# A change to a kernel

A Trainium2 kernel in Tile for eight cores. Each change is traced through the code before it is run; then its result is given, and at the end why.

## The inputs

From the reference program:

~~~python
D_MODEL = 1024
BATCH = 1
SEQ = 1024
DEPTH = 1
GRID_W = 64
CTX_LEN = 256
EPS = 1e-6
ROPE_THETA = 10000.0
Q_BLOCK = 128
BRANCH_WIDTH = D_MODEL // 2
N_BRANCH = 3
DA_HEADS = 4
DA_V_DIM = BRANCH_WIDTH // DA_HEADS
DA_QK_DIM = DA_V_DIM // 2
POOL_WINDOWS = (2, 4, 8, 16)
POOL_GROUPS = 4
POOL_GROUP = BRANCH_WIDTH // POOL_GROUPS
WA_HEAD_DIM = 64
WA_HEADS = BRANCH_WIDTH // WA_HEAD_DIM
WA_KV_HEADS = 2
WA_GROUP = WA_HEADS // WA_KV_HEADS
WA_WINDOW = 128
WA_BLOCK = 128
D_FF = ((8 * D_MODEL + 3 * 256 - 1) // (3 * 256)) * 256
IN_SPLITS = (
    DA_HEADS * 2 * DA_QK_DIM,
    DA_HEADS * 2 * DA_QK_DIM,
    DA_HEADS * DA_V_DIM,
    BRANCH_WIDTH,
    WA_HEADS * WA_HEAD_DIM,
    WA_KV_HEADS * WA_HEAD_DIM,
    WA_KV_HEADS * WA_HEAD_DIM,
    N_BRANCH * D_MODEL,
)
kernel_name = 'hybrid_diffattn_pool_swa_adaln_block'
_drawn_inputs = setup_float32
def setup_float32(seed: int = 0) -> dict:
    key = jax.random.key(0)
    ks = jax.random.split(key, 17)
    def nrm(k, shape, s):
        return jax.random.normal(k, shape, jnp.float32) * s
    return {
        'x': nrm(ks[0], (BATCH, SEQ, D_MODEL), 1.0),
        'c': nrm(ks[1], (BATCH, D_MODEL), 1.0),
        'ctx': nrm(ks[2], (BATCH, CTX_LEN, D_MODEL), 1.0),
        'c_ctx': nrm(ks[3], (D_MODEL,), 1.0),
        'w_ada': nrm(ks[4], (DEPTH, D_MODEL, 6 * D_MODEL), 0.5 * D_MODEL ** -0.5),
        'b_ada': nrm(ks[5], (DEPTH, 6 * D_MODEL), 0.02),
        'norm_g': 1.0 + nrm(ks[6], (DEPTH, 4, D_MODEL), 0.02),
        'w_in': nrm(ks[7], (DEPTH, D_MODEL, IN_WIDTH), D_MODEL ** -0.5),
        'da_lambda': nrm(ks[8], (DEPTH, 4, DA_QK_DIM), 0.1),
        'da_subln_g': 1.0 + nrm(ks[9], (DEPTH, DA_V_DIM), 0.02),
        'pool_w': nrm(ks[10], (DEPTH, POOL_GROUPS, POOL_GROUP, POOL_GROUP), POOL_GROUP ** -0.5),
        'pool_scale': 1.0 + nrm(ks[11], (DEPTH, BRANCH_WIDTH), 0.02),
        'wa_sink': nrm(ks[12], (DEPTH, WA_HEADS), 0.5),
        'w_branch': nrm(ks[13], (DEPTH, N_BRANCH, BRANCH_WIDTH, D_MODEL), BRANCH_WIDTH ** -0.5),
        'w_out': nrm(ks[14], (DEPTH, D_MODEL, D_MODEL), D_MODEL ** -0.5),
        'w_ffn_in': nrm(ks[15], (DEPTH, D_MODEL, 2 * D_FF), D_MODEL ** -0.5),
        'w_ffn_out': nrm(ks[16], (DEPTH, D_FF, D_MODEL), D_FF ** -0.5),
    }
def setup_float32(seed=0):
    import zlib
    import numpy as np
    out = dict(_drawn_inputs(seed))
    spreads = {}
    factors = {'norm_g': 4.145, 'da_lambda': 5.024, 'da_subln_g': 8.0, 'pool_scale': 8.0, 'wa_sink': 8.0}
    for name, (base, spread) in spreads.items():
        noise = np.random.default_rng([zlib.crc32(name.encode()), seed]).standard_normal(out[name].shape)
        drawn = base * np.exp(spread * noise) if base else spread * noise
        out[name] = jnp.asarray(drawn.astype(out[name].dtype))
    for name, factor in factors.items():
        out[name] = (out[name] * factor).astype(out[name].dtype)
    return out
def setup_inputs():
    return {k: jnp.asarray(v).astype(jnp.bfloat16) for k, v in setup_float32(0).items()}
~~~

## The kernel

This version passes the check below. Parts that the changes do not touch are left out, as marked.

~~~python
import math
import numpy as np
import concourse.bass as bass
from concourse import mybir
from concourse.libnrt import (
    PhysicalAddress,
    get_dma_mask_from_physical,
    logical_to_physical_core_id,
)
BF = mybir.dt.bfloat16
F32 = mybir.dt.float32
AL = mybir.AluOpType
AF = mybir.ActivationFunctionType
AX = mybir.AxisListType
POOL = mybir.EngineType.Pool
PE = mybir.EngineType.PE
SP = mybir.EngineType.SP
GROUPS = [list(range(8))]
NEG = -1.0e30
EPS = 1e-6
def input_shard_spec():
    return {
        "w_branch": (None, None, None, "hbm"),
        "w_out": (None, "hbm", None),
        "w_ffn_out": (None, "hbm", None),
        "pool_w": (None, "hbm", None, None),
        "pool_scale": (None, "hbm"),
        "wa_sink": (None, "hbm"),
    }
def _bf16(a):
    import ml_dtypes
    return np.ascontiguousarray(a).astype(ml_dtypes.bfloat16)
def _tables():
    ident = np.eye(128, dtype=np.float32)
    perm = np.zeros((128, 128), np.float32)
# ... lines 36 to 43 left out
    sn = np.sin(ang)[:, p].T.reshape(128, 8, 128)
    rope = np.zeros((8, 128, 2, 2, 128), np.float32)
    q = np.arange(128)[:, None]
    j = np.arange(128)[None, :]
    before = np.where(j >= q, 0.0, NEG)
    after = np.where(j <= q, 0.0, NEG)
    full = np.full((128, 128), NEG)
    mask = np.zeros((8, 128, 2, 2, 128), np.float32)
    pm = np.zeros((8, 128, 2, 2, 256), np.float32)
    ph = np.zeros((8, 16, 2, 256), np.float32)
    for r in range(8):
        pr, s = r // 2, r % 2
        for i, t in enumerate((r, r ^ 1)):
            rope[r, :, 0, i] = cs[:, t]
            rope[r, :, 1, i] = sn[:, t]
            if t % 2 == 0:
                mask[r, :, i, 0] = after
                mask[r, :, i, 1] = full if pr == 0 else before
            else:
                mask[r, :, i, 0] = before
                mask[r, :, i, 1] = full if pr == 3 else after
        for gi in range(2):
            w = (2, 4, 8, 16)[2 * s + gi]
            for o in range(256):
                rel = o ^ (128 * s)
                t = pr * 256 + o
                lo, hi = max(t - w // 2, 0), min(t + w - w // 2, 1024)
                for src in range(lo, hi):
                    k = src - pr * 256
                    v = 1.0 / (hi - lo)
                    if 0 <= k < 256:
                        pm[r, k % 128, (k // 128) ^ s, gi, rel] += v
                    elif k < 0:
                        ph[r, k + 8, gi, rel] += v
                    else:
                        ph[r, 8 + k - 256, gi, rel] += v
                pm[r, o % 128, (o // 128) ^ s, gi, rel] -= 1.0
    return ident, perm, rope.reshape(8, 128, 2, 256), mask.reshape(8, 128, 2, 256), pm, ph
def kernel(tc, ins, outs):
    nc = tc.nc
    with (
        tc.sbuf_pool(name="big", bufs=1) as sb,
        tc.sbuf_pool(name="wk", bufs=2) as wk,
        tc.psum_pool(name="ps", bufs=2) as ps,
        tc.manual_schedule(),
    ):
        _body(tc, nc, ins, outs, sb, wk, ps)
def _peer(arm, rank):
    phys = logical_to_physical_core_id(arm.logical - arm.logical % 8 + rank)
    pa = PhysicalAddress.from_phys(phys)
    mask = get_dma_mask_from_physical(arm.pa.phys, pa.phys)
    return pa, mask
def _body(tc, nc, ins, outs, sb, wk, ps):
    ident_np, perm_np, rope_np, mask_np, pm_np, ph_np = _tables()
    d_ident = nc.inline_tensor(_bf16(ident_np), name="c_ident")
    d_perm = nc.inline_tensor(_bf16(perm_np), name="c_perm")
    d_rope = nc.inline_tensor(_bf16(rope_np), name="c_rope")
    d_mask = nc.inline_tensor(_bf16(mask_np), name="c_mask")
    d_pm = nc.inline_tensor(_bf16(pm_np), name="c_pm")
    d_ph = nc.inline_tensor(_bf16(ph_np), name="c_ph")
    scr = nc.dram_tensor("scr", [16, 128], BF)
    def T(shape, dt, name, pool=sb, **kw):
        return pool.tile(shape, dt, name=name, **kw)
    def pS(name):
        return ps.tile([128, 1024], F32, name=name, tag="S")
    def pW(name, dt=F32):
        return ps.tile([128, 512 if dt == F32 else 1024], dt, name=name, tag="w", bufs=4)
    mod1 = T([128, 8, 2, 2], F32, "mod1")
    mod2 = T([128, 8, 4], F32, "mod2")
    kk = T([128, 4, 3, 320], BF, "kk")
    vv = T([128, 4, 2, 320], BF, "vv")
    vc = T([128, 2, 320], BF, "vc")
    yT = T([128, 2, 2, 6, 128], BF, "yT")
    mixr = T([128, 1024], BF, "mixr")
    h2T = T([128, 2, 8, 128], BF, "h2T")
    ffr = T([128, 1024], BF, "ffr")
    fin = T([128, 1024], BF, "fin")
    gat = nc.dram_tensor("gat", [2, 8, 128, 512], BF)
    ident = T([128, 128], BF, "ident")
    perm = T([128, 128], BF, "perm")
    crow = T([16, 128], BF, "crow")
    rows = T([68, 128], BF, "rows")
# ... lines 126 to 129 left out
    W1 = sb.tile([128, 8, 1408], BF, name="W1", tag="W1")
# ... lines 131 to 133 left out
    Wo = Wbo[:, 6144:10240].rearrange("p (k f) -> p k f", k=4)
    rope = T([128, 2, 256], BF, "rope")
    mask = T([128, 2, 256], BF, "mask")
    pm = T([128, 2, 2, 256], BF, "pm")
    ph = T([16, 2, 256], BF, "ph")
    poolw = T([128, 2, 128], BF, "poolw")
    g13 = T([128, 2, 1024], BF, "g13")
    gsub = T([128, 128], BF, "gsub")
    lamv = T([128, 4, 64], BF, "lamv")
    sink = T([128, 4], BF, "sink")
    CK, CV, CVW, CKW, CU, CQ, CQW = 0, 256, 512, 576, 640, 896, 1152
    w_in = ins["w_in"][0].rearrange("(k p) f -> p k f", p=128)
    w_ada = ins["w_ada"][0].rearrange("(k p) f -> p k f", p=128)
    w_fi = ins["w_ffn_in"][0].rearrange("(k p) f -> p k f", p=128)
    ld = nc.sync.dma_start
    nc.scalar.dma_start(out=crow[0:8, :], in_=ins["c"][0].rearrange("(k p) -> k p", p=128))
    nc.scalar.dma_start(out=crow[8:16, :], in_=ins["c_ctx"].rearrange("(k p) -> k p", p=128))
    pid = nc.sync.partition_id()
    par = pid % 2
    pair = pid // 2
    def load_cols(dst_off, n, base, step):
        ld(out=W1[:, :, dst_off : dst_off + n], in_=w_in[:, :, bass.ds(par * step + base, n)])
    n_after = [0]
    def after(src):
        i = n_after[0]
        n_after[0] += 1
        ld(out=scr[i : i + 1, 0:1], in_=src)
    ld(out=wa1[:], in_=w_ada[:, :, bass.ds(pid * 256, 256)])
    ld(out=ident[:], in_=d_ident[:, :])
    ld(out=xC[0:64, :], in_=ins["ctx"][0, bass.ds(pair * 64, 64), :])
    ld(out=xC[64:72, :], in_=ins["x"][0, bass.ds((pair * 256 + 1016) % 1024, 8), :])
    ld(out=xC[72:80, :], in_=ins["x"][0, bass.ds((pair * 256 + 256) % 1024, 8), :])
    ld(out=xA[:, 0, :], in_=ins["x"][0, bass.ds(pid * 128, 128), :])
    ld(out=xA[:, 1, :], in_=ins["x"][0, bass.ds(pair * 256 + (128 - par * 128), 128), :])
    load_cols(CK, 256, 512, 256)
    ld(out=rows[0:48, :], in_=ins["b_ada"][0].rearrange("(k p) -> k p", p=128))
    ld(out=rows[48:56, :], in_=ins["norm_g"][0, 0].rearrange("(k p) -> k p", p=128))
    ld(out=rows[56:64, :], in_=ins["norm_g"][0, 2].rearrange("(k p) -> k p", p=128))
    ld(out=rows[64:66, :], in_=ins["pool_scale"][0].rearrange("(k p) -> k p", p=128))
    ld(out=rows[66:68, :], in_=ins["pool_scale"][0].rearrange("(k p) -> k p", p=128))
    load_cols(CKW, 64, 2560, 64)
    ld(out=perm[:], in_=d_perm[:, :])
    ld(out=rope[:], in_=d_rope[bass.ds(pid, 1)].rearrange("a p b c -> (a p) b c"))
    load_cols(CV, 256, 1024, 256)
    load_cols(CVW, 64, 2688, 64)
    load_cols(CQ, 256, 0, 256)
    load_cols(CQW, 256, 2048, 256)
    load_cols(CU, 256, 1536, 256)
    ld(out=pm[:], in_=d_pm[bass.ds(pid, 1)].rearrange("a p b c d -> (a p) b c d"))
    ld(out=ph[:], in_=d_ph[bass.ds(pid, 1)].rearrange("a p b c -> (a p) b c"))
    ld(out=poolw[:], in_=ins["pool_w"][0].rearrange("g c d -> c g d"))
    ld(out=lamv[:], in_=ins["da_lambda"].broadcast_to([128, 4, 64]))
    ld(out=sink[:], in_=ins["wa_sink"].broadcast_to([128, 4]))
    ld(out=gsub[:], in_=ins["da_subln_g"].broadcast_to([128, 128]))
    ld(out=mask[:], in_=d_mask[bass.ds(pid, 1)].rearrange("a p b c -> (a p) b c"))
    nhalf = T([128, 1], F32, "nhalf")
    nc.vector.memset(nhalf[:], -0.5)
    zero = T([128, 512], BF, "zero")
    nc.vector.memset(zero[:], 0.0)
    def warm(n):
        pz = pW("pz")
        for _ in range(n):
            nc.tensor.matmul(pz[:], zero[:, 0:128], zero[:], start=True, stop=True)
    def rsqrt(out, ss, scale, eps, rowsq=None, n=128):
        t = T([128, 1], F32, "rs_t", wk, bufs=4)
        if rowsq is None:
            nc.vector.tensor_scalar(out=t[0:n], in0=ss, scalar1=scale, scalar2=eps, op0=AL.mult, op1=AL.add)
        else:
            nc.vector.scalar_tensor_tensor(out=t[0:n], in0=ss, scalar=scale, in1=rowsq, op0=AL.mult, op1=AL.add)
        nc.gpsimd.tensor_tensor(out=out, in0=t[0:n], in1=nhalf[0:n], op=AL.pow)
    with tc.collective(
        replica_groups=GROUPS,
        shared_outs=[mod1[:], mod2[:], kk[:], vv[:], vc[:], yT[:], mixr[:], h2T[:], ffr[:], gat[:, :, :, :]],
        sems=14,
    ) as cc:
        (s_a1, s_a2, s_k, s_v, s_y1, s_yO, s_yP, s_m, s_h, s_f0, s_f1, s_o0, s_o1, _) = cc.sems
        def send_partner(pairs, sem, acq):
            for arm in tc.SwitchCoreId([POOL], n=128):
                pa, m = _peer(arm, (arm.logical % 8) ^ 1)
                for dst, src in pairs:
                    cc.remote_dma(dst, src, remote_sem=sem, pid=pa.pnc, routing_id=pa.rid, dma_engine_mask=m)
            cc.wait_inc(sem, 16 * len(pairs), acquire=acq, expected_ns=1800)
        ct = T([16, 128], F32, "ct")
        nc.scalar.activation(out=ct[:], in_=crow[:], func=AF.Tanh, scale=0.5)
        cs_ = T([16, 128], BF, "cs_")
        nc.vector.scalar_tensor_tensor(out=ct[:], in0=ct[:], scalar=1.0, in1=crow[:], op0=AL.add, op1=AL.mult)
        nc.vector.tensor_scalar_mul(out=cs_[:], in0=ct[:], scalar1=0.5)
        warm(6)
        pc = pW("pc", BF)
        nc.tensor.transpose(pc[:, 0:16], cs_[:], ident[0:16, 0:16])
        sc = T([128, 8, 2], BF, "sc")
        nc.vector.tensor_copy(out=sc[:], in_=pc[:, 0:16].rearrange("p (c k) -> p k c", c=2))
        warm(3)
        pa1 = pW("pa1")
        for i in range(2):
            for k in range(8):
                nc.tensor.matmul(pa1[:, 2 * i : 2 * i + 2], wa1[:, k, i * 128 : i * 128 + 128], sc[:, k, :], start=(k == 0), stop=(k == 7))
        m1 = T([128, 2, 2], F32, "m1")
        nc.vector.tensor_copy(out=m1[:], in_=pa1[:, 0:4].rearrange("p (i c) -> p i c", i=2))
        inc = cc.remote_dma_broadcast_einops(mod1[:], m1[:], remote_sem=s_a1, repeat="R p a c -> S p R a c")
        cc.wait_inc(s_a1, inc, acquire=[mod1[:]])
        warm(4)
        pxs = [pW("px%d" % j, BF) for j in range(4)]
        xns = {}
        rss = {}
        def stats(t):
            n = 128 if t < 2 else 80
            src = xA[:, t, :] if t < 2 else xC[:, :]
            ss = [T([128, 1], F32, "sx%d%d" % (t, i)) for i in range(2)]
            j0 = T([128, 512], BF, "junkh", wk)
            nc.scalar.activation(out=j0[0:n], in_=src[:, 0:512], func=AF.Square, accum_out=ss[0][0:n])
            j1 = T([128, 512], BF, "junkv", wk, bufs=1)
            nc.vector.tensor_tensor_reduce(out=j1[0:n], in0=src[:, 512:1024], in1=src[:, 512:1024], op0=AL.mult, op1=AL.add, scale=1.0, scalar=0.0, accum_out=ss[1][0:n])
            q_ = T([128, 1], F32, "rs_u", wk)
            nc.vector.tensor_scalar(out=q_[0:n], in0=ss[0][0:n], scalar1=1.0 / 1024, scalar2=EPS, op0=AL.mult, op1=AL.add)
            rss[t] = T([128, 1], F32, "rsx%d" % t)
            rsqrt(rss[t][0:n], ss[1][0:n], 1.0 / 1024, 0.0, rowsq=q_[0:n], n=n)
        def scaled(t):
            n = 128 if t < 2 else 80
            src = xA[:, t, :] if t < 2 else xC[:, :]
            xn = T([128, 1024], BF, "xn", wk)
            nc.vector.tensor_scalar_mul(out=xn[0:n], in0=src, scalar1=rss[t][0:n])
            lo = (80, 208, 0)[t]
            for k in range(8):
                nc.tensor.transpose(pxs[k // 2][:, (k % 2) * 336 + lo : (k % 2) * 336 + lo + n], xn[0:n, k * 128 : k * 128 + 128], ident[0:n, 0:n])
        stats(2)
        stats(0)
        scaled(2)
        stats(1)
        scaled(0)
        pr_ = ps.tile([128, 2048], BF, name="pr_", tag="S")
        nc.tensor.transpose(pr_[:, 0:68], rows[:], ident[0:68, 0:68])
        cT = T([128, 68], F32, "cT")
        nc.vector.tensor_copy(out=cT[:], in_=pr_[:, 0:68])
        scaled(1)
        m1v = mod1[:].rearrange("p r a c -> p (r a) c")
        gs = T([128, 8, 2], F32, "gs")
        sh = T([128, 8, 2], F32, "sh")
        def bc(o):
            return cT[:, o : o + 8].unsqueeze(2).broadcast_to([128, 8, 2])
        nc.vector.tensor_add(out=sh[:], in0=m1v[:, 0:8, :], in1=bc(0))
        nc.vector.scalar_tensor_tensor(out=gs[:], in0=m1v[:, 8:16, :], scalar=1.0, in1=bc(8), op0=AL.add, op1=AL.add)
        nc.vector.tensor_mul(out=gs[:], in0=gs[:], in1=bc(48))
        hT = T([128, 8, 336], BF, "hT")
        for j in (0, 2, 1, 3):
            for k in (2 * j, 2 * j + 1):
                for lo, hi, c in ((64, 336, 0), (0, 64, 1)):
                    src = pxs[j][:, (k % 2) * 336 + lo : (k % 2) * 336 + hi]
                    if j in (0, 1):
                        nc.vector.tensor_scalar(out=hT[:, k, lo:hi], in0=src, scalar1=gs[:, k, c : c + 1], scalar2=sh[:, k, c : c + 1], op0=AL.mult, op1=AL.add)
                    else:
                        nc.scalar.activation(out=hT[:, k, lo:hi], in_=src, func=AF.Identity, scale=gs[:, k, c : c + 1], bias=sh[:, k, c : c + 1])
        KO = (0, 1, 4, 5, 2, 3, 6, 7)
        HX = slice(80, 336)
        def roped_a(psrc, dst=None):
            raw = T([128, 256], BF, "raw", wk)
            if dst is None:
                nc.scalar.copy(out=raw[:], in_=psrc[:, 0:256])
            else:
                nc.scalar.copy(out=raw[:], in_=psrc[:, 80:336])
                nc.scalar.copy(out=dst[:, 256:320], in_=psrc[:, 0:64])
            return raw
        def roped_b(dst, raw):
            pp = pW("pp")
            nc.tensor.matmul(pp[:, 0:256], perm[:], raw[:], start=True, stop=True)
            t1 = T([128, 256], BF, "t1", wk)
            nc.vector.tensor_mul(out=t1[:], in0=raw[:], in1=rope[:, 0, :])
            t2 = T([128, 256], BF, "t2", wk)
            nc.vector.tensor_mul(out=t2[:], in0=pp[:, 0:256], in1=rope[:, 1, :])
            nc.vector.tensor_add(out=dst[:, 0:256], in0=t1[:], in1=t2[:])
        todo = []
        def flush():
            while todo:
                roped_b(*todo.pop(0))
        kwd = T([128, 8, 128], BF, "kwd")
        for c in range(2):
            nc.gpsimd.tensor_copy(out=kwd[:, :, c * 64 : c * 64 + 64], in_=W1[:, :, CKW : CKW + 64])
        for h in range(3):
            pk = pW("pk")
            for i, k in enumerate(KO):
                w_ = W1[:, k, CK + h * 128 : CK + h * 128 + 128] if h < 2 else kwd[:, k, :]
                nc.tensor.matmul(pk[:, 0:336], w_, hT[:, k, :], start=(i == 0), stop=(i == 7))
                if i == 3:
                    flush()
            todo.append((kk[:, 0, h, :], roped_a(pk, kk[:, 0, h, :])))
        def slots(arm):
            r = arm.logical % 8
            for d in (1, 2, 3):
                pa, m = _peer(arm, (r + 2 * d) % 8)
                yield (4 - d if r % 2 == 0 else d), dict(pid=pa.pnc, routing_id=pa.rid, dma_engine_mask=m)
        for t in range(3):
            n = 128 if t < 2 else 64
            vlo = (80, 208, 0)[t]
            pv = pW("pv")
            for k in range(8):
                nc.tensor.matmul(pv[0:n, 0:320], hT[:, k, vlo : vlo + n], W1[:, k, CV : CV + 320], start=(k == 0), stop=(k == 7))
                if k == 2:
                    flush()
            if t < 2:
                nc.vector.tensor_copy(out=vv[:, 0, t, :], in_=pv[:, 0:320])
# ... lines 334 to 346 left out
        after(kk[0:1, 0, 2, 0:1])
        ld(out=wa2[:], in_=w_ada[:, :, bass.ds(pid * 512 + 2048, 512)])
        after(vc[0:1, 0, 0:1])
        for b in range(3):
            ld(out=Wg[:, :, b, :], in_=w_in[:, :, bass.ds(par * 512 + (2816 + b * 1024), 512)])
        ld(out=g13[:, 0, :], in_=ins["norm_g"][0, 1:2, :].broadcast_to([128, 1024]))
        ld(out=g13[:, 1, :], in_=ins["norm_g"][0, 3:4, :].broadcast_to([128, 1024]))
# ... lines 354 to 357 left out
        ld(out=Wo, in_=ins["w_out"][0].rearrange("(k p) f -> p k f", p=128))
        fillers = []
        def fill(n=1):
            for _ in range(n):
                if fillers:
                    fillers.pop(0)()
        qT = T([128, 2, 256], BF, "qT")
        qwT = T([128, 2, 256], BF, "qwT")
        u = T([128, 3, 256], BF, "u")
        def q_unit(dst, col):
            pq = pW("pq")
            for k in range(8):
                nc.tensor.matmul(pq[:, 0:256], W1[:, k, col : col + 128], hT[:, k, HX], start=(k == 0), stop=(k == 7))
                if k == 3:
                    flush()
            todo.append((dst, roped_a(pq)))
        def u_unit(t):
            n = 128 if t < 2 else 16
            lo = (80, 208, 64)[t]
            pu = pW("pu")
            for k in range(8):
                nc.tensor.matmul(pu[0:n, 0:256], hT[:, k, lo : lo + n], W1[:, k, CU : CU + 256], start=(k == 0), stop=(k == 7))
                if k == 3:
                    flush()
            nc.scalar.copy(out=u[0:n, t, :], in_=pu[0:n, 0:256])
# ... lines 383 to 391 left out
        def ada2():
            pa2 = pW("pa2")
            for i in range(4):
                for k in range(8):
                    nc.tensor.matmul(pa2[:, i : i + 1], wa2[:, k, i * 128 : i * 128 + 128], sc[:, k, 0:1], start=(k == 0), stop=(k == 7))
            m2 = T([128, 4], F32, "m2")
            nc.vector.tensor_copy(out=m2[:], in_=pa2[:, 0:4])
            inc = cc.remote_dma_broadcast_einops(mod2[:], m2[:], remote_sem=s_a2, repeat="R p a -> S p R a")
            cc.wait_inc(s_a2, inc, acquire=[mod2[:]])
        def ada2_post():
            nc.vector.tensor_add(out=mt[:], in0=mod2[:].rearrange("p r a -> p (r a)"), in1=cT[:, 16:48])
            nc.vector.scalar_tensor_tensor(out=gs2[:], in0=mt[:, 16:24], scalar=1.0, in1=cT[:, 56:64], op0=AL.add, op1=AL.mult)
            nc.vector.tensor_copy(out=mtb[:], in_=mt[:])
        pls = {}
        def pool_unit(gi):
            pp = pW("ppool")
            for t in range(2):
                nc.tensor.matmul(pp[:, 0:256], u[:, t, gi * 128 : gi * 128 + 128], pm[:, t, gi, :], start=(t == 0), stop=False)
            nc.tensor.matmul(pp[:, 0:256], u[0:16, 2, gi * 128 : gi * 128 + 128], ph[:, gi, :], start=False, stop=True)
            pls[gi] = pl = T([128, 256], BF, "pl", wk)
            nc.vector.tensor_copy(out=pl[:], in_=pp[:, 0:256])
        def pool_unit2(gi):
            py = pW("py")
            nc.tensor.matmul(py[:, 0:256], poolw[:, gi, :], pls[gi][:], start=True, stop=True)
            nc.vector.tensor_scalar_mul(
                out=yT[:, 0, :, 2 + gi, :], in0=py[:, 0:256].rearrange("p (t n) -> p t n", t=2), scalar1=cT[:, 64 + gi : 65 + gi]
            )
        def pool_a():
            pool_unit(0)
            pool_unit(1)
            ada2()
            pool_unit2(0)
            pool_unit2(1)
        lp = T([128, 64], F32, "lp")
        ls = T([128, 2], F32, "ls")
        for i in range(2):
            nc.vector.tensor_tensor_reduce(out=lp[:], in0=lamv[:, 2 * i, :], in1=lamv[:, 2 * i + 1, :], op0=AL.mult, op1=AL.add, scale=1.0, scalar=0.0, accum_out=ls[:, i : i + 1])
        le = T([128, 2], F32, "le")
        nc.scalar.activation(out=le[:], in_=ls[:], func=AF.Exp)
        nlam = T([128, 1], F32, "nlam")
        nc.vector.scalar_tensor_tensor(out=nlam[:], in0=le[:, 1:2], scalar=-0.2, in1=le[:, 0:1], op0=AL.add, op1=AL.subtract)
        nsink = T([128, 4], F32, "nsink")
        nc.vector.tensor_scalar_mul(out=nsink[:], in0=sink[:], scalar1=-1.0)
        gT = T([128, 4, 3, 256], BF, "gT")
        def gate_unit(b, dt_):
            def run():
                pg = pW("pg")
                for k in range(8):
                    nc.tensor.matmul(pg[:, 0:256], Wg[:, k, b, dt_ * 128 : dt_ * 128 + 128], hT[:, k, HX], start=(k == 0), stop=(k == 7))
                nc.scalar.activation(out=gT[:, dt_, b, :], in_=pg[:, 0:256], func=AF.Tanh, scale=0.5)
            return run
        gg = T([128, 2, 1024], BF, "gg")
        def gg_unit(i, hf):
            def run():
                c0 = (0, 24)[i]
                pg = pW("pgb")
                for k in range(4):
                    nc.tensor.matmul(pg[:, k * 128 : k * 128 + 128], mtb[:, c0 + hf * 4 + k : c0 + hf * 4 + k + 1].broadcast_to([128, 128]), ident[:], start=True, stop=True)
                nc.vector.tensor_mul(out=gg[:, i, hf * 512 : hf * 512 + 512], in0=pg[:], in1=g13[:, i, hf * 512 : hf * 512 + 512])
            return run
        late = T([128, 2, 1024], F32, "late", tag="e5")
        m01 = late[:, 0, :].rearrange("p (a n) -> p a n", a=4)
        x1 = late[:, 1, :]
        def merge01_unit(dt_):
            def run():
                pmg = pW("pmg")
                for b in range(2):
                    for kt in range(4):
                        nc.tensor.matmul(
                            pmg[:, b * 256 : b * 256 + 256], Wb[:, b, kt, dt_ * 128 : dt_ * 128 + 128],
                            yT[:, kt // 2, :, 2 * b + kt % 2, :], start=(kt == 0), stop=(kt == 3),
                        )
                mm = T([128, 512], F32, "mm", wk)
                nc.vector.scalar_tensor_tensor(out=mm[:], in0=gT[:, dt_, 0:2].rearrange("p b n -> p (b n)"), scalar=1.0, in1=pmg[:], op0=AL.add, op1=AL.mult)
                nc.gpsimd.tensor_add(out=m01[:, dt_, :], in0=mm[:, 0:256], in1=mm[:, 256:512])
            return run
        q_unit(qT[:, 0, :], CQ)
        flush()
        fillers.append(lambda: q_unit(qT[:, 1, :], CQ + 128))
        for h in range(2):
            fillers.append(lambda h=h: q_unit(qwT[:, h, :], CQW + h * 128))
        for t in range(3):
            fillers.append(lambda t=t: u_unit(t))
        fillers.append(pool_a)
        for b in range(3):
            for dt_ in range(4):
                fillers.append(gate_unit(b, dt_))
        fillers.append(ada2_post)
        for i in range(2):
            for hf in range(2):
                fillers.append(gg_unit(i, hf))
        pyts = {}
        class Item:
            pass
        def da_s(it, c):
            t, h = it.t, it.h
            if c == 0:
                it.sums = T([128, 2, 2], F32, "sums", wk)
                it.S, it.C, it.P = {}, {}, {}
            it.S[c], it.C[c] = pS("S%d" % c), pW("C%d" % c)
            q_ = qT[c * 64 : c * 64 + 64, h, t * 128 : t * 128 + 128]
            for j in range(2):
                nc.tensor.matmul(it.S[c][:, j * 512 : j * 512 + 512], q_, kk[c * 64 : c * 64 + 64, 2 * j : 2 * j + 2, h, 0:256], start=True, stop=True)
            nc.tensor.matmul(it.C[c][:, 0:256], q_, kk[c * 64 : c * 64 + 64, :, h, 256:320], start=True, stop=True)
        def da_exp(it, c):
            S, C = it.S[c], it.C[c]
            mx = T([128, 2], F32, "mx2", wk)
            nc.vector.tensor_reduce(out=mx[:, 0:1], in_=S[:], axis=AX.X, op=AL.max)
            nc.vector.tensor_reduce(out=mx[:, 1:2], in_=C[:, 0:256], axis=AX.X, op=AL.max)
            nm = T([128, 1], F32, "nm", wk)
            nc.vector.tensor_scalar(out=nm[:], in0=mx[:, 0:1], scalar1=mx[:, 1:2], scalar2=-0.125, op0=AL.max, op1=AL.mult)
            it.P[c] = P = T([128, 1280], BF, "Pd%d" % c, wk)
            nc.scalar.activation(out=P[:, 0:1024], in_=S[:], func=AF.Exp, bias=nm[:], scale=0.125, accum_out=it.sums[:, 0, c : c + 1])
            nc.scalar.activation(out=P[:, 1024:1280], in_=C[:, 0:256], func=AF.Exp, bias=nm[:], scale=0.125, accum_out=it.sums[:, 1, c : c + 1])
        def da_comb(it):
            it.s01 = s01 = T([128, 2], F32, "s01", wk)
            nc.vector.tensor_add(out=s01[:], in0=it.sums[:, 0, :], in1=it.sums[:, 1, :])
            cf = T([128, 1], F32, "cf", wk)
            nc.vector.reciprocal(out=cf[:], in_=s01[:, 1:2])
            nc.vector.scalar_tensor_tensor(out=cf[:], in0=s01[:, 0:1], scalar=cf[:], in1=nlam[:], op0=AL.mult, op1=AL.mult)
            it.s2 = s2 = T([128, 1], F32, "s2", wk)
            nc.vector.scalar_tensor_tensor(out=s2[:], in0=s01[:, 0:1], scalar=EPS, in1=s01[:, 0:1], op0=AL.mult, op1=AL.mult)
            it.a = T([128, 1280], BF, "a_", wk)
            for lo, hi in ((0, 640), (640, 1280)):
                nc.vector.tensor_scalar_mul(out=it.P[1][:, lo:hi], in0=it.P[1][:, lo:hi], scalar1=cf[:])
                nc.vector.tensor_add(out=it.a[:, lo:hi], in0=it.P[0][:, lo:hi], in1=it.P[1][:, lo:hi])
        def da_t(it):
            it.aT = T([128, 1280], BF, "aT", wk, bufs=1)
            for half in range(2):
                pt = pW("pt", BF)
                for c in range(5):
                    nc.tensor.transpose(pt[:, c * 128 : c * 128 + 128], it.a[:, (half * 5 + c) * 128 : (half * 5 + c) * 128 + 128], ident[:])
                nc.scalar.copy(out=it.aT[:, half * 640 : half * 640 + 640], in_=pt[:, 0:640])
        def da_pv(it):
            t, h = it.t, it.h
            it.po = po = pW("po")
            for c in range(10):
                v_ = vv[:, c // 2, c % 2, h * 128 : h * 128 + 128] if c < 8 else vc[:, c - 8, h * 128 : h * 128 + 128]
                nc.tensor.matmul(po[:, 0:128], it.aT[:, c * 128 : c * 128 + 128], v_, start=(c == 0), stop=(c == 9))
            it.ss = ss = T([128, 1], F32, "ss", wk)
            jk = T([128, 128], BF, "jk", wk)
            nc.scalar.activation(out=jk[:], in_=po[:, 0:128], func=AF.Square, accum_out=ss[:])
        def da_norm(it):
            it.rs = T([128, 1], F32, "rs", wk)
            rsqrt(it.rs[:], it.ss[:], 1.0 / 128, 0.0, rowsq=it.s2[:])
        def da_y(it):
            pyts[it.t, it.h] = pyt = T([128, 128], BF, "pyt%d%d" % (it.t, it.h))
            nc.vector.scalar_tensor_tensor(out=pyt[:], in0=it.po[:, 0:128], scalar=it.rs[:], in1=gsub[:], op0=AL.mult, op1=AL.mult)
        def da_out(t):
            py = pW("pyt", BF)
            for h in range(2):
                nc.tensor.transpose(py[:, h * 128 : h * 128 + 128], pyts[t, h][:], ident[:])
            nc.vector.tensor_scalar_mul(out=yT[:, 0, t, 0:2, :], in0=py[:, 0:256].rearrange("p (h n) -> p h n", h=2), scalar1=0.8)
# ... lines 545 to 547 left out
        def wa_scores(t, h):
            if h == 0:
                wst[t] = (T([128, 4], F32, "den", wk), T([128, 4], F32, "nmw", wk))
            den, nm = wst[t]
            hp = slice((h % 2) * 64, (h % 2) * 64 + 64)
            q_ = qwT[hp, h // 2, t * 128 : t * 128 + 128]
            S = pS("Sw")
            own, oth = t * 128, 128 - t * 128
            nc.tensor.matmul(S[:, 128:256], ident[:], mask[:, t, 0:128], start=True, stop=False)
            nc.tensor.matmul(S[:, 128:256], q_, kwA[hp, 0, oth : oth + 128], start=False, stop=True)
            nc.tensor.matmul(S[:, 704:832], ident[:], mask[:, t, 128:256], start=True, stop=False)
            nc.tensor.matmul(S[:, 704:832], q_, kwA[hp, 3 if t == 0 else 1, oth : oth + 128], start=False, stop=True)
            nc.tensor.matmul(S[:, 0:128], q_, kwA[hp, 0, own : own + 128], start=True, stop=True)
            nc.tensor.matmul(S[:, 256:320], q_, kwA[hp, 0, 256:320], start=True, stop=True)
            nc.tensor.matmul(S[:, 512:704], q_, kwA[hp, 1:4, 256:320], start=True, stop=True)
            Sv = S[:].rearrange("p (b c) -> p b c", b=2)[:, :, 0:320]
            mx = T([128, 1], F32, "mx", wk)
            nc.vector.tensor_reduce(out=mx[:], in_=Sv, axis=AX.XY, op=AL.max)
            nc.vector.scalar_tensor_tensor(out=nm[:, h : h + 1], in0=mx[:], scalar=-0.125, in1=nsink[:, h : h + 1], op0=AL.mult, op1=AL.min)
            P = T([128, 640], BF, "Pw", wk, bufs=3)
            nc.scalar.activation(out=P[:].rearrange("p (b c) -> p b c", b=2), in_=Sv, func=AF.Exp, bias=nm[:, h : h + 1], scale=0.125, accum_out=den[:, h : h + 1])
            return P
        wpo = {}
        def wa_apply(t, h, P):
            pt = pW("pt", BF)
            for c in range(5):
                nc.tensor.transpose(pt[:, c * 128 : c * 128 + 128], P[:, c * 128 : c * 128 + 128], ident[:])
            PT = T([128, 640], BF, "PTw", wk)
            if h % 2:
                nc.vector.tensor_copy(out=PT[:], in_=pt[:, 0:640])
            else:
                nc.scalar.copy(out=PT[:], in_=pt[:, 0:640])
            return PT
        def wa_pv(t, h, PT):
            if h == 0:
                wpo[t] = pW("po")
            po = wpo[t]
            vs = [vv[:, 0, t, 256:320], vv[:, 0, 1 - t, 256:320], vc[:, 0, 256:320], vc[:, 1, 256:320], vv[:, 3 if t == 0 else 1, 1 - t, 256:320]]
            for c in range(5):
                nc.tensor.matmul(po[:, h * 64 : h * 64 + 64], PT[:, c * 128 : c * 128 + 128], vs[c], start=(c == 0), stop=(c == 4))
        def wa_out(t):
            den, nm = wst[t]
            esk = T([128, 4], F32, "esk", wk)
            nc.vector.tensor_add(out=esk[:], in0=nm[:], in1=sink[:])
            nc.scalar.activation(out=esk[:], in_=esk[:], func=AF.Exp)
            nc.vector.tensor_add(out=den[:], in0=den[:], in1=esk[:])
            nc.vector.reciprocal(out=den[:], in_=den[:])
            nc.vector.tensor_tensor(
                out=ycs[t][:].rearrange("p (h e) -> p h e", h=4), in0=wpo[t][:, 0:256].rearrange("p (h e) -> p h e", h=4),
                in1=den[:].unsqueeze(2).broadcast_to([128, 4, 64]), op=AL.mult,
            )
        def wa_out2(t):
            py = pW("pyt", BF)
            for i in range(2):
                nc.tensor.transpose(py[:, i * 128 : i * 128 + 128], ycs[t][:, i * 128 : i * 128 + 128], ident[:])
            nc.vector.tensor_copy(out=yT[:, 0, t, 4:6, :], in_=py[:, 0:256].rearrange("p (i n) -> p i n", i=2))
        its = []
        for h in range(2):
            for t in range(2):
                it = Item()
                it.t, it.h = t, h
                its.append(it)
        da_s(its[0], 0)
        da_s(its[0], 1)
        prev = None
        for i, it in enumerate(its):
            if i:
                da_s(it, 1)
            da_exp(it, 0)
            if i == 0:
                da_exp(it, 1)
            fill(2)
            if i >= 2:
                da_y(its[i - 2])
            if prev:
                da_comb(prev)
                da_t(prev)
                da_exp(it, 1)
            if i < 3:
                da_s(its[i + 1], 0)
            fill(2)
            if prev:
                da_pv(prev)
                da_norm(prev)
            prev = it
        wa = [(t, h) for t in range(2) for h in range(4)]
        Ps = {0: wa_scores(*wa[0])}
        da_y(its[2])
        da_comb(prev)
        da_t(prev)
        fill(1)
        Ps[1] = wa_scores(*wa[1])
        da_pv(prev)
        da_norm(prev)
        da_out(0)
        PTs = {0: wa_apply(*wa[0], Ps.pop(0))}
        da_y(prev)
        for i in range(2, len(wa) + 2):
            if i < len(wa):
                Ps[i] = wa_scores(*wa[i])
            if i - 1 < len(wa):
                PTs[i - 1] = wa_apply(*wa[i - 1], Ps.pop(i - 1))
            if i == 2:
                da_out(1)
                send_partner([(yT[:, 1, 1 - t, 0:4, :], yT[:, 0, t, 0:4, :]) for t in range(2)], s_y1, [yT[:, 1, :, 0:4, :]])
                for dt_ in range(4):
                    fillers.append(merge01_unit(dt_))
            fill(1)
            wa_pv(*wa[i - 2], PTs.pop(i - 2))
            if wa[i - 2][1] == 3:
                wa_out(wa[i - 2][0])
            if i == 6:
                wa_out2(0)
                send_partner([(yT[:, 1, 1, 4:6, :], yT[:, 0, 0, 4:6, :])], s_yO, [yT[:, 1, 1, 4:6, :]])
        fill(20)
        wa_out2(1)
        send_partner([(yT[:, 1, 0, 4:6, :], yT[:, 0, 1, 4:6, :])], s_yP, [yT[:, 1, 0, 4:6, :]])
        mT = T([128, 4, 256], BF, "mT")
        def merge2(t):
            tt = slice(t * 128, t * 128 + 128)
            for half in range(2):
                dts = slice(2 * half, 2 * half + 2)
                pmg = pW("pmg2")
                for j in range(2):
                    for kt in range(4):
# ... lines 673 to 680 left out
        merge2(1)
        pmo = pS("pmo")
        for k in range(4):
            for hf in range(2):
                nc.tensor.matmul(pmo[:, hf * 512 : hf * 512 + 512], mT[:, k, 128:256], Wo[:, k, hf * 512 : hf * 512 + 512], start=(k == 0), stop=(k == 3))
        mixs = T([128, 1024], BF, "mixs", tag="snd")
        nc.scalar.copy(out=mixs[:, 0:512], in_=pmo[:, 0:512])
        nc.vector.tensor_copy(out=mixs[:, 512:1024], in_=pmo[:, 512:1024])
        send_partner([(mixr[:], mixs[:])], s_m, [mixr[:]])
        merge2(0)
        pmo = pS("pmo")
        for k in range(4):
            for hf in range(2):
                nc.tensor.matmul(pmo[:, hf * 512 : hf * 512 + 512], mT[:, k, 0:128], Wo[:, k, hf * 512 : hf * 512 + 512], start=(k == 0), stop=False)
        for hf in range(2):
            nc.tensor.matmul(pmo[:, hf * 512 : hf * 512 + 512], ident[:], mixr[:, hf * 512 : hf * 512 + 512], start=False, stop=True)
        H = [slice(0, 512), slice(512, 1024)]
        gated = T([128, 1024], F32, "gated", tag="e3")
        def sq_half(src, hf, ss):
            ss.append(T([128, 1], F32, "ssh%d" % hf, wk))
            junk = T([128, 512], BF, "junkh", wk)
            nc.scalar.activation(out=junk[:], in_=src, func=AF.Square, accum_out=ss[hf][:])
        def sq_rs(ss, scale, eps):
            t = T([128, 1], F32, "rs_u", wk)
            nc.vector.tensor_scalar(out=t[:], in0=ss[0][:], scalar1=scale, scalar2=eps, op0=AL.mult, op1=AL.add)
            rs = T([128, 1], F32, "rs", wk)
            rsqrt(rs[:], ss[1][:], scale, 0.0, rowsq=t[:])
            return rs
        ss = []
        for hf in range(2):
            sq_half(pmo[:, H[hf]], hf, ss)
            nc.vector.tensor_mul(out=gated[:, H[hf]], in0=pmo[:, H[hf]], in1=gg[:, 0, H[hf]])
        rs = sq_rs(ss, 1.0 / 1024, 4 * EPS)
        ss = []
# ... lines 715 to 718 left out
        xn = T([128, 1024], BF, "xn", wk)
# ... lines 720 to 733 left out
        def ff_in(pf, f, lo, hi):
            a, b = lo // 128, (hi + 127) // 128
            for hf in range(2):
                for k in range(8):
                    nc.tensor.matmul(pf[:, hf * 256 + lo : hf * 256 + hi], Wf[hf][:, k, f * 128 : f * 128 + 128], h2T[:, a:b, k, :], start=(k == 0), stop=(k == 7))
        def ff_act(pf, f):
            th = T([128, 256], BF, "th", wk)
            nc.scalar.activation(out=th[:], in_=pf[:, 0:256], func=AF.Tanh, scale=0.5)
            sg = T([128, 256], F32, "sg", wk)
            nc.vector.scalar_tensor_tensor(out=sg[:], in0=th[:], scalar=1.0, in1=pf[:, 0:256], op0=AL.add, op1=AL.mult)
            nc.vector.tensor_mul(out=actT[:, f, :], in0=sg[:], in1=pf[:, 256:512])
# ... lines 745 to 772 left out
        ss = []
# ... lines 774 to 803 left out
~~~

## The check

Each version is built for the chip and then run in the instruction-level simulator with its race detector on. The run must end, and the outputs must be finite and agree with the reference within bounds. A version can fail by a data race, a semaphore race, a deadlock, NaN or inf, wrong values, a read of memory that it has not written, or a refusal by the build. The simulator fills memory that was never written with NaN and refuses most reads of bytes that still belong to an earlier tile. Tile gives a tile its slot at its first write; tiles of one tag take their slots in the order in which the code first writes them, while other ready work may be reordered; a deadlock over slots is found when the kernel is built.

## Change 1, to the kernel above

~~~diff
--- before.py
+++ after.py
@@ -102,6 +102,7 @@
     d_pm = nc.inline_tensor(_bf16(pm_np), name="c_pm")
     d_ph = nc.inline_tensor(_bf16(ph_np), name="c_ph")
     scr = nc.dram_tensor("scr", [16, 128], BF)
+    scrf = nc.dram_tensor("scrf", [1, 1], F32)
     def T(shape, dt, name, pool=sb, **kw):
         return pool.tile(shape, dt, name=name, **kw)
     def pS(name):
@@ -165,35 +166,19 @@
     ld(out=xC[72:80, :], in_=ins["x"][0, bass.ds((pair * 256 + 256) % 1024, 8), :])
     ld(out=xA[:, 0, :], in_=ins["x"][0, bass.ds(pid * 128, 128), :])
     ld(out=xA[:, 1, :], in_=ins["x"][0, bass.ds(pair * 256 + (128 - par * 128), 128), :])
-    load_cols(CK, 256, 512, 256)
     ld(out=rows[0:48, :], in_=ins["b_ada"][0].rearrange("(k p) -> k p", p=128))
     ld(out=rows[48:56, :], in_=ins["norm_g"][0, 0].rearrange("(k p) -> k p", p=128))
     ld(out=rows[56:64, :], in_=ins["norm_g"][0, 2].rearrange("(k p) -> k p", p=128))
     ld(out=rows[64:66, :], in_=ins["pool_scale"][0].rearrange("(k p) -> k p", p=128))
     ld(out=rows[66:68, :], in_=ins["pool_scale"][0].rearrange("(k p) -> k p", p=128))
-    load_cols(CKW, 64, 2560, 64)
-    ld(out=perm[:], in_=d_perm[:, :])
-    ld(out=rope[:], in_=d_rope[bass.ds(pid, 1)].rearrange("a p b c -> (a p) b c"))
-    load_cols(CV, 256, 1024, 256)
-    load_cols(CVW, 64, 2688, 64)
-    load_cols(CQ, 256, 0, 256)
-    load_cols(CQW, 256, 2048, 256)
-    load_cols(CU, 256, 1536, 256)
-    ld(out=pm[:], in_=d_pm[bass.ds(pid, 1)].rearrange("a p b c d -> (a p) b c d"))
-    ld(out=ph[:], in_=d_ph[bass.ds(pid, 1)].rearrange("a p b c -> (a p) b c"))
-    ld(out=poolw[:], in_=ins["pool_w"][0].rearrange("g c d -> c g d"))
-    ld(out=lamv[:], in_=ins["da_lambda"].broadcast_to([128, 4, 64]))
-    ld(out=sink[:], in_=ins["wa_sink"].broadcast_to([128, 4]))
-    ld(out=gsub[:], in_=ins["da_subln_g"].broadcast_to([128, 128]))
-    ld(out=mask[:], in_=d_mask[bass.ds(pid, 1)].rearrange("a p b c -> (a p) b c"))
     nhalf = T([128, 1], F32, "nhalf")
     nc.vector.memset(nhalf[:], -0.5)
     zero = T([128, 512], BF, "zero")
     nc.vector.memset(zero[:], 0.0)
     def warm(n):
-        pz = pW("pz")
+        pz = pS("pz")
         for _ in range(n):
-            nc.tensor.matmul(pz[:], zero[:, 0:128], zero[:], start=True, stop=True)
+            nc.tensor.matmul(pz[:, 0:512], zero[:, 0:128], zero[:], start=True, stop=True)
     def rsqrt(out, ss, scale, eps, rowsq=None, n=128):
         t = T([128, 1], F32, "rs_t", wk, bufs=4)
         if rowsq is None:
@@ -223,13 +208,30 @@
         nc.tensor.transpose(pc[:, 0:16], cs_[:], ident[0:16, 0:16])
         sc = T([128, 8, 2], BF, "sc")
         nc.vector.tensor_copy(out=sc[:], in_=pc[:, 0:16].rearrange("p (c k) -> p k c", c=2))
-        warm(3)
+        warm(1)
         pa1 = pW("pa1")
         for i in range(2):
             for k in range(8):
                 nc.tensor.matmul(pa1[:, 2 * i : 2 * i + 2], wa1[:, k, i * 128 : i * 128 + 128], sc[:, k, :], start=(k == 0), stop=(k == 7))
         m1 = T([128, 2, 2], F32, "m1")
         nc.vector.tensor_copy(out=m1[:], in_=pa1[:, 0:4].rearrange("p (i c) -> p i c", i=2))
+        ld(out=scrf[:, :], in_=m1[0:1, 0, 0:1])
+        load_cols(CK, 256, 512, 256)
+        load_cols(CKW, 64, 2560, 64)
+        ld(out=perm[:], in_=d_perm[:, :])
+        ld(out=rope[:], in_=d_rope[bass.ds(pid, 1)].rearrange("a p b c -> (a p) b c"))
+        load_cols(CV, 256, 1024, 256)
+        load_cols(CVW, 64, 2688, 64)
+        load_cols(CQ, 256, 0, 256)
+        load_cols(CQW, 256, 2048, 256)
+        load_cols(CU, 256, 1536, 256)
+        ld(out=pm[:], in_=d_pm[bass.ds(pid, 1)].rearrange("a p b c d -> (a p) b c d"))
+        ld(out=ph[:], in_=d_ph[bass.ds(pid, 1)].rearrange("a p b c -> (a p) b c"))
+        ld(out=poolw[:], in_=ins["pool_w"][0].rearrange("g c d -> c g d"))
+        ld(out=lamv[:], in_=ins["da_lambda"].broadcast_to([128, 4, 64]))
+        ld(out=sink[:], in_=ins["wa_sink"].broadcast_to([128, 4]))
+        ld(out=gsub[:], in_=ins["da_subln_g"].broadcast_to([128, 128]))
+        ld(out=mask[:], in_=d_mask[bass.ds(pid, 1)].rearrange("a p b c -> (a p) b c"))
         inc = cc.remote_dma_broadcast_einops(mod1[:], m1[:], remote_sem=s_a1, repeat="R p a c -> S p R a c")
         cc.wait_inc(s_a1, inc, acquire=[mod1[:]])
         warm(4)
@@ -239,14 +241,19 @@
         def stats(t):
             n = 128 if t < 2 else 80
             src = xA[:, t, :] if t < 2 else xC[:, :]
+            rss[t] = T([128, 1], F32, "rsx%d" % t)
             ss = [T([128, 1], F32, "sx%d%d" % (t, i)) for i in range(2)]
+            if t == 2:
+                j0 = T([128, 1024], BF, "xn", wk)
+                nc.scalar.activation(out=j0[0:n], in_=src, func=AF.Square, accum_out=ss[0][0:n])
+                rsqrt(rss[t][0:n], ss[0][0:n], 1.0 / 1024, EPS, n=n)
+                return
             j0 = T([128, 512], BF, "junkh", wk)
             nc.scalar.activation(out=j0[0:n], in_=src[:, 0:512], func=AF.Square, accum_out=ss[0][0:n])
             j1 = T([128, 512], BF, "junkv", wk, bufs=1)
             nc.vector.tensor_tensor_reduce(out=j1[0:n], in0=src[:, 512:1024], in1=src[:, 512:1024], op0=AL.mult, op1=AL.add, scale=1.0, scalar=0.0, accum_out=ss[1][0:n])
             q_ = T([128, 1], F32, "rs_u", wk)
             nc.vector.tensor_scalar(out=q_[0:n], in0=ss[0][0:n], scalar1=1.0 / 1024, scalar2=EPS, op0=AL.mult, op1=AL.add)
-            rss[t] = T([128, 1], F32, "rsx%d" % t)
             rsqrt(rss[t][0:n], ss[1][0:n], 1.0 / 1024, 0.0, rowsq=q_[0:n], n=n)
         def scaled(t):
             n = 128 if t < 2 else 80
@@ -260,11 +267,13 @@
         stats(0)
         scaled(2)
         stats(1)
-        scaled(0)
         pr_ = ps.tile([128, 2048], BF, name="pr_", tag="S")
         nc.tensor.transpose(pr_[:, 0:68], rows[:], ident[0:68, 0:68])
         cT = T([128, 68], F32, "cT")
-        nc.vector.tensor_copy(out=cT[:], in_=pr_[:, 0:68])
+        nc.scalar.copy(out=cT[:], in_=pr_[:, 0:68])
+        warm(1)
+        scaled(0)
+        warm(1)
         scaled(1)
         m1v = mod1[:].rearrange("p r a c -> p (r a) c")
         gs = T([128, 8, 2], F32, "gs")
@@ -275,15 +284,16 @@
         nc.vector.scalar_tensor_tensor(out=gs[:], in0=m1v[:, 8:16, :], scalar=1.0, in1=bc(8), op0=AL.add, op1=AL.add)
         nc.vector.tensor_mul(out=gs[:], in0=gs[:], in1=bc(48))
         hT = T([128, 8, 336], BF, "hT")
-        for j in (0, 2, 1, 3):
-            for k in (2 * j, 2 * j + 1):
+        for k in (0, 7, 1, 6, 2, 5, 3, 4):
+            j = k // 2
+            if True:
                 for lo, hi, c in ((64, 336, 0), (0, 64, 1)):
                     src = pxs[j][:, (k % 2) * 336 + lo : (k % 2) * 336 + hi]
-                    if j in (0, 1):
+                    if k < 5:
                         nc.vector.tensor_scalar(out=hT[:, k, lo:hi], in0=src, scalar1=gs[:, k, c : c + 1], scalar2=sh[:, k, c : c + 1], op0=AL.mult, op1=AL.add)
                     else:
                         nc.scalar.activation(out=hT[:, k, lo:hi], in_=src, func=AF.Identity, scale=gs[:, k, c : c + 1], bias=sh[:, k, c : c + 1])
-        KO = (0, 1, 4, 5, 2, 3, 6, 7)
+        KO = (0, 7, 1, 2, 6, 3, 5, 4)
         HX = slice(80, 336)
         def roped_a(psrc, dst=None):
             raw = T([128, 256], BF, "raw", wk)
@@ -465,11 +475,10 @@
                 nc.vector.scalar_tensor_tensor(out=mm[:], in0=gT[:, dt_, 0:2].rearrange("p b n -> p (b n)"), scalar=1.0, in1=pmg[:], op0=AL.add, op1=AL.mult)
                 nc.gpsimd.tensor_add(out=m01[:, dt_, :], in0=mm[:, 0:256], in1=mm[:, 256:512])
             return run
-        q_unit(qT[:, 0, :], CQ)
-        flush()
-        fillers.append(lambda: q_unit(qT[:, 1, :], CQ + 128))
         for h in range(2):
-            fillers.append(lambda h=h: q_unit(qwT[:, h, :], CQW + h * 128))
+            q_unit(qT[:, h, :], CQ + h * 128)
+        for h in range(2):
+            q_unit(qwT[:, h, :], CQW + h * 128)
         for t in range(3):
             fillers.append(lambda t=t: u_unit(t))
         fillers.append(pool_a)
@@ -608,46 +617,54 @@
                 it.t, it.h = t, h
                 its.append(it)
         da_s(its[0], 0)
+        flush()
         da_s(its[0], 1)
         prev = None
         for i, it in enumerate(its):
             if i:
                 da_s(it, 1)
+            if i == 0:
+                fill(1)
             da_exp(it, 0)
+            if i >= 2:
+                da_norm(its[i - 2])
+            fill(1)
             if i == 0:
                 da_exp(it, 1)
-            fill(2)
-            if i >= 2:
-                da_y(its[i - 2])
+            fill(1)
             if prev:
                 da_comb(prev)
                 da_t(prev)
+            if i >= 2:
+                da_y(its[i - 2])
+            if i:
                 da_exp(it, 1)
             if i < 3:
                 da_s(its[i + 1], 0)
             fill(2)
             if prev:
                 da_pv(prev)
-                da_norm(prev)
             prev = it
         wa = [(t, h) for t in range(2) for h in range(4)]
         Ps = {0: wa_scores(*wa[0])}
-        da_y(its[2])
+        da_norm(its[2])
         da_comb(prev)
         da_t(prev)
+        da_y(its[2])
         fill(1)
         Ps[1] = wa_scores(*wa[1])
         da_pv(prev)
-        da_norm(prev)
         da_out(0)
         PTs = {0: wa_apply(*wa[0], Ps.pop(0))}
-        da_y(prev)
+        da_norm(prev)
         for i in range(2, len(wa) + 2):
             if i < len(wa):
                 Ps[i] = wa_scores(*wa[i])
             if i - 1 < len(wa):
                 PTs[i - 1] = wa_apply(*wa[i - 1], Ps.pop(i - 1))
             if i == 2:
+                da_y(prev)
+            if i == 3:
                 da_out(1)
                 send_partner([(yT[:, 1, 1 - t, 0:4, :], yT[:, 0, t, 0:4, :]) for t in range(2)], s_y1, [yT[:, 1, :, 0:4, :]])
                 for dt_ in range(4):
~~~

### Trace

1. The diff, hunk by hunk.
 - (a) New DRAM tensor `scrf` [1, 1] F32.
 - (b) Sixteen loads (W1 columns, `perm`, `rope`, `pm`, `ph`, `poolw`, `lamv`, `sink`, `gsub`, `mask`) leave the head. `warm` moves from tag "w" to tag "S" and writes columns 0:512.
 - (c) `warm(3)` becomes `warm(1)`. `ld(out=scrf[:, :], in_=m1[0:1, 0, 0:1])` is followed by the sixteen loads.
 - (d) `stats(2)` uses one 1024-wide Square into a tile named "xn" and `rsqrt` without `rowsq`.
 - (e) The copy into `cT` goes to ScalarE and before `scaled(0)`; two `warm(1)` calls are added.
 - (f) The hT loop gets a new k order and engine split; `KO` is new.
 - (g) All four q units run at once and leave `fillers`.
 - (h) The attention loop is reordered: `flush`, `fill`, `da_norm`, `da_y`, `da_out(1)` and the s_y1 send.

2. `scrf` and the moved loads. Can the sync queue stall for ever behind the copy of `m1`? `m1` needs `pa1`, which needs `wa1`, `sc` and `ident`; `ld(out=wa1[:]...)` and `ld(out=ident[:]...)` stay ahead of it, and `crow` comes on the scalar queue. `cs_`, `pc` and `sc` need nothing that moved. The stall ends. Source and destination are both [1, 1] F32, with no cast; `scrf` has one writer and no reader.

3. First reads of the moved tiles. W1 is first read by `kwd` and `pk`; `perm` and `rope` in `roped_b`; `pm`, `ph` and `poolw` in the pool units; `lamv` at `lp`; `sink` at `nsink`; `gsub` in `da_y`; `mask` in `wa_scores`. All stand after the new load position. `rows`, which `cT` needs, stays at the head (48+8+8+2+2 = 68 rows). The tags of `wa1`, `xA` and `xC` are declared in left-out lines; the moved loads keep their order against the `wa1` load, which remains first.

4. `warm` on tag "S". S holds 2 tiles of 4096 bytes, two banks each. Through this phase the S tiles are pz(6), pz(1), pz(4), `pr_`, pz(1), pz(1). The last may need the slot of `pr_`, released by `nc.scalar.copy(out=cT[:], ...)`; that copy waits only for the Squares ahead of it on ScalarE and for the `pr_` transpose. Meanwhile `pxs` occupies all four "w" slots, from `scaled(2)` until hT is done. Does anything else ask for "w" there? Only the `warm` calls would have, and they now use S. `pz[:, 0:512]` is one bank of F32.

5. `stats(2)`. `xC` is loaded on rows 0:80, and the old code paired unsliced `src` with `j0[0:n]`, n = 80; the new Square keeps that. `ss[0]` holds the sum over all 1024 columns, and the `rowsq is None` path gives (sum/1024 + EPS)^-0.5, the same formula. `ss[1]` for t = 2 is neither written nor read, so it takes no slot.
 The "xn" tag has 2 buffers. First writes: junk, scaled(2), scaled(0), scaled(1). scaled(0) takes a slot after the Square, and scaled(1) after scaled(2)'s transposes. Both waits look backwards. scaled(0) writes all 128 rows before they are read.

6. `cT` on ScalarE: bf16 read from PSUM, fp32 write to SBUF, both legal. Its first readers, `sh` and `gs` through `bc`, come later.

7. The hT loop. Trips: k = 0 VectorE, 7 ScalarE, 1 V, 6 S, 2 V, 5 S, 3 V, 4 V. Banks j = k//2: j = 0 and 1 only VectorE, j = 3 only ScalarE, but `pxs[2]` is read by ScalarE for k = 5 and VectorE for k = 4. The old split by j never shared a bank here. Is that a collision? The Trainium skill's PSUM page says that two engines on one bank and quadrant collide even when both only read. But both reads are of one tile, and Tile orders any same-bank pair of two engines within a tensor; k = 4 comes after k = 5 in code, so VectorE waits for ScalarE there. The kernel has the same shape later: `sq_half(pmo[:, H[hf]]...)` on ScalarE beside `nc.vector.tensor_mul(... in0=pmo[:, H[hf]] ...)`. No cycle arises, since ScalarE's k = 5 needs nothing from VectorE's k = 4.
 `KO` = 0,7,1,2,6,3,5,4 contains each k once; start at i = 0 and stop at i = 7 remain right.

8. The q units. q0 appends; q1 at k = 3 flushes q0; qw0 flushes q1; qw1 flushes qw0; the explicit `flush()` after `da_s(its[0], 0)` does qw1. its[0] reads qT h = 0, already written in code order. `raw` (2 buffers): each is read by `roped_b` before a third is written. `qwT` is complete before `wa_scores`.

9. "w" liveness in code order. C0, then `pp` (released), C1, then `pu`: three at most. i = 1: C1, one of pg/pt, later C0 of item 2 and po0: two. i = 2: po0, C0, C1 = 3; `da_exp(it, 0)` frees C0; with pg or pt, 3; `da_y(its[0])` frees po0. i = 3 is the same with po1. After the loop: po2 with pt = 2; `da_y(its[2])` frees it before `da_pv(prev)` takes po3. po3 with `pyt` or `pt` is 2; `da_y(prev)` at i == 2 frees it before `wa_pv` takes its own. Never above 4.
 S: two tiles in `da_s(it, 1)`, both freed by the two `da_exp` calls before `da_s(its[i + 1], 0)`.

10. Does da_y sit behind something that needs its slot? At i = 2 the VectorE order is comb(1), da_y(0), then the maxima of exp(2,1). The aT copies are on ScalarE, so da_y(0) does not wait for da_t(1).

11. wk tiles with longer lives. `s2` and `ss` of item 0 now live until `da_norm(its[0])` at i = 2, before `da_comb` and `da_pv` of item 1 write theirs: at most one live of two. Items 2 and 3: norm(2) precedes comb(3), and norm(3) follows pv(3). `rs` is written in norm and read in the next da_y. Pd0, Pd1 and `sums` reach two. aT (1 buffer): da_t(i+1) follows da_pv(i).

12. Each da_y must precede its da_out. `da_out(0)` needs items 0 and 2, done. `da_out(1)` at i == 3 needs items 1 and 3; `da_y(prev)` runs at i == 2.

13. Filler count: 3 u + pool_a + 12 gates + ada2_post + 4 gg = 21. The loop takes 5+4+4+4 = 17, ending with ada2_post, so gg units follow `mtb`. Then 1 gg, 1 at i = 2, and gg at i = 3 and 4; the merges, appended at i = 3 after the send, run at i = 5 to 8. u precedes pool_a, and gates precede merges.

14. Semaphores. s_y1 is still sent before s_yO (i == 6) and s_yP, one use each with 16 per pair. `yT[:, 0, t, 0:4, :]` is complete from pool_unit2 and both da_out calls. Every core sends before its merges wait, so no cross-core cycle forms. By its data, mod2's broadcast depends only on `wa2` and `sc`. Lines 334 to 346 and 383 to 391 are left out; the diff changes nothing there.

15. Weighing. No fault was followed to a failure. SBUF growth is nil and the new values match the old formulas. The riskiest new access is the pair of reads of `pxs[2]` by ScalarE (k = 5) and VectorE (k = 4); both are of one PSUM tile, which Tile serializes, in the order `for k in (0, 7, 1, 6, 2, 5, 3, 4)`. The forecast is that the version passes, with the remaining doubt on the left-out tags.

Verdict before the run: it passes the check (chance of passing: 88 in 100).

### Result

The version passed the check.

## Why change 1 passed

A near version deadlocked:

~~~text
concourse.bass_interp.DeadlockException: Deadlock detected!
Tile pz_269 (needed by I-270, InstMatmult from kernel.py::181) is waiting for a slot of tag 'w' of pool 'ps' (bufs=4); all of that tag's slots are held by px0_219, px1_220, px2_221, px3_222.
If the tiles on a line above must be live at the same time, raise bufs= for their tag or give some of them another tag.
Core 0, ins I-273, InstMatmult from kernel.py::265 deadlocked waiting for instruction I-270, InstMatmult from kernel.py::181 to start in instruction I-273
Core 0, ins I-274, InstMatmult from kernel.py::265 deadlocked waiting for instruction I-273, InstMatmult from kernel.py::265 to start in instruction I-274
[cut]
~~~

From that version to this one:

~~~diff
--- before.py
+++ after.py
@@ -177,7 +177,7 @@
     nc.vector.memset(zero[:], 0.0)
     def warm(n):
-        pz = pW("pz")
+        pz = pS("pz")
         for _ in range(n):
-            nc.tensor.matmul(pz[:], zero[:, 0:128], zero[:], start=True, stop=True)
+            nc.tensor.matmul(pz[:, 0:512], zero[:, 0:128], zero[:], start=True, stop=True)
     def rsqrt(out, ss, scale, eps, rowsq=None, n=128):
         t = T([128, 1], F32, "rs_t", wk, bufs=4)
~~~

The place most likely to break is a `warm` call made while `pxs` is live. Tag "w" has `bufs=4`, and each of the four `px` tiles gets its slot when `scaled(2)` first writes it. Their last readers are the hT trips, which need the transposes of `scaled(0)` and `scaled(1)`. Change 1 puts `warm(1)` before each of those two.

With `pz = pW("pz")` the near version asked for a fifth "w" slot: `pz_269`, needed by I-270, found all four "held by px0_219, px1_220, px2_221, px3_222". I-273 waited for I-270 to start; I-273 is likely a transpose in `scaled(0)`, since the message does not name the call. So the slots could not be freed before the matmul that waited for one. The build refused it, and nothing reached a chip.

`pz = pS("pz")` breaks the cycle. Tag "S" has two slots; the last `pz` may need the one of `pr_`, which is freed by `nc.scalar.copy(out=cT[:], in_=pr_[:, 0:68])`, which stands in the code before either new `warm(1)` and is independent of both. The deciding rule, a tile holding its slot until its last access (for the `px` tiles, their last read), fits the message and the code.

Before the change `warm` also used "w" safely, because no call fell between the first write of the `px` tiles and their last reads: `warm(4)` came before any `px` tile was written.

The trace in hindsight. The forecast was right. Step 4 decided it: it found `pxs` holding all four "w" slots from `scaled(2)` until hT is done, saw that only `warm` would have asked for another, and traced the "S" slot of `pr_` back to the ScalarE copy.

Step 15 named the two-engine reads of `pxs[2]` as riskiest; the near run shows the tighter place was step 4's.

Two small counts in the trace are off, and neither touches the verdict. Step 1(g) says that all four q units leave `fillers`, but the first was called directly before the change, so three leave it. Step 11 says that `Pd1` reaches two, but `da_comb(prev)` finishes with it before the next item's `da_exp(it, 1)` writes it, so in code order one is live.

The pass settles for the simulator the doubt about left-out tags in steps 3 and 15; behaviour on a chip was not run. Step 3's tags of `wa1`, `xA` and `xC`, and step 14's lines 334 to 346 and 383 to 391, rested on left-out lines.

To carry over, for an engine order fixed as here by `tc.manual_schedule()`: when a PSUM tile is newly requested between the first write and the last read of other tiles, count the live slots of its tag there; if they are full and the new instruction precedes, on its engine, work that the last readers of those tiles need, the order cannot run as it stands, and possible cures are another tag, another place in the order, or more `bufs` for the tag.
